# A change to a kernel

A Trainium2 kernel in Tile. Each change is traced through the code before it is run; then its result is given, and at the end why.

## The inputs

From the reference program:

~~~python
D_MODEL = 1024
BATCH = 1
SEQ = 512
DEPTH = 1
NSA_HEADS = 16
NSA_KV_GROUPS = 2
NSA_HEADS_PER_GROUP = NSA_HEADS // NSA_KV_GROUPS
NSA_HEAD_DIM = 64
CMP_BLOCK = 32
CMP_STRIDE = 16
CMP_HIDDEN = 256
SLC_BLOCK = 64
SLC_TOPN = 16
WINDOW = 512
Q_BLOCK = 128
ROPE_THETA = 500000.0
ROPE_DIM = NSA_HEAD_DIM // 4
FORCED_SCORE = 1.0e4
RET_HEADS = 8
RET_KEY_DIM = 64
RET_VAL_DIM = 128
RET_CHUNK = 128
RET_ROPE_THETA = 10000.0
D_FF = 2816
EPS = 1e-6
GN_EPS = 1e-5
NEG_INF = -1e30
NSA_Q_W = NSA_HEADS * NSA_HEAD_DIM
NSA_KV_W = NSA_KV_GROUPS * NSA_HEAD_DIM
NSA_GATE_W = 3 * NSA_HEADS
RET_QK_W = RET_HEADS * RET_KEY_DIM
RET_V_W = RET_HEADS * RET_VAL_DIM
IN_WIDTHS = (NSA_Q_W, NSA_KV_W, NSA_KV_W, NSA_KV_W, NSA_KV_W, NSA_KV_W, NSA_KV_W,
             NSA_GATE_W, RET_QK_W, RET_QK_W, RET_V_W, RET_V_W, 2 * D_MODEL)
D_IN = sum(IN_WIDTHS)
kernel_name = "hybrid_nsa_retention_macaron"
_drawn_inputs = setup_inputs
def setup_inputs(seed: int = 0) -> dict:
    key = jax.random.key(seed)
    ks = jax.random.split(key, 24)
    f32 = jnp.float32
    def w(k, shape, fan_in):
        return jax.random.normal(k, shape, f32) * (fan_in ** -0.5)
    def gain(k, shape):
        return 1.0 + 0.02 * jax.random.normal(k, shape, f32)
    L = DEPTH
    return {
        "x": jax.random.normal(ks[0], (BATCH, SEQ, D_MODEL), f32),
        "ffn1_norm": gain(ks[1], (L, D_MODEL)),
        "ffn1_w_gate": w(ks[2], (L, D_MODEL, D_FF), D_MODEL),
        "ffn1_w_up": w(ks[3], (L, D_MODEL, D_FF), D_MODEL),
        "ffn1_w_down": w(ks[4], (L, D_FF, D_MODEL), D_FF),
        "mix_norm": gain(ks[5], (L, D_MODEL)),
        "w_in": w(ks[6], (L, D_MODEL, D_IN), D_MODEL),
        "cmp_pos_emb": 0.1 * jax.random.normal(ks[7], (L, CMP_BLOCK, NSA_HEAD_DIM), f32),
        "cmp_k_w1": w(ks[8], (L, CMP_BLOCK * NSA_HEAD_DIM, CMP_HIDDEN), CMP_BLOCK * NSA_HEAD_DIM),
        "cmp_k_w2": w(ks[9], (L, CMP_HIDDEN, NSA_HEAD_DIM), CMP_HIDDEN),
        "cmp_v_w1": w(ks[10], (L, CMP_BLOCK * NSA_HEAD_DIM, CMP_HIDDEN), CMP_BLOCK * NSA_HEAD_DIM),
        "cmp_v_w2": w(ks[11], (L, CMP_HIDDEN, NSA_HEAD_DIM), CMP_HIDDEN),
        "ret_gn_gain": gain(ks[12], (L, RET_HEADS, RET_VAL_DIM)),
        "w_branch_nsa": w(ks[13], (L, NSA_Q_W, D_MODEL), NSA_Q_W),
        "w_branch_ret": w(ks[14], (L, RET_V_W, D_MODEL), RET_V_W),
        "w_out": w(ks[15], (L, D_MODEL, D_MODEL), D_MODEL),
        "ffn2_norm": gain(ks[16], (L, D_MODEL)),
        "ffn2_w_gate": w(ks[17], (L, D_MODEL, D_FF), D_MODEL),
        "ffn2_w_up": w(ks[18], (L, D_MODEL, D_FF), D_MODEL),
        "ffn2_w_down": w(ks[19], (L, D_FF, D_MODEL), D_FF),
        "final_norm": gain(ks[20], (D_MODEL,)),
    }
def setup_inputs(seed=0):
    import zlib
    import numpy as np
    out = dict(_drawn_inputs(seed))
    spreads = {}
    factors = {'ffn1_norm': 5.488,
     'mix_norm': 4.097,
     'cmp_pos_emb': 46.688,
     'ret_gn_gain': 23.187,
     'ffn2_norm': 20.517,
     'final_norm': 25.781}
    for name, (base, spread) in spreads.items():
        noise = np.random.default_rng([zlib.crc32(name.encode()), seed]).standard_normal(out[name].shape)
        drawn = base * np.exp(spread * noise) if base else spread * noise
        out[name] = __import__('jax').numpy.asarray(drawn.astype(out[name].dtype))
    for name, factor in factors.items():
        out[name] = (out[name] * factor).astype(out[name].dtype)
    return out
~~~

## The kernel

This version passes the check below. Parts that the changes do not touch are left out, as marked.

~~~python
import numpy as np
from contextlib import ExitStack
import concourse.bass as bass
import concourse.tile as tile
from concourse import mybir
from concourse.masks import make_identity
from concourse._compat import with_exitstack
F32 = mybir.dt.float32
F32R = mybir.dt.float32r
AF = mybir.ActivationFunctionType
ALU = mybir.AluOpType
AX = mybir.AxisListType
PSUM = bass.MemoryType.PSUM
W1, W2, W3 = 1, .6, .6
D = 1024
S = 512
NT = 4
ND = 8
DFF = 2816
NF = 22
EPS = 1e-6
GN_EPS = 1e-5
C_Q, C_KC, C_KW, C_QR, C_KR, C_VR, C_GR, C_GA, C_GB = 0, 1024, 1536, 1840, 2352, 2864, 3888, 4912, 5936
class Layer:
    def __init__(self, ctx, tc, a, out):
        self.ctx, self.tc, self.nc, self.a, self.out = ctx, tc, tc.nc, a, out
    def split(self, hi, lo, src, he="act", le="dve"):
        nc = self.nc
        if he == "act":
            nc.scalar.activation(hi, src, AF.Copy)
        elif he == "pool":
            nc.gpsimd.tensor_scalar(hi, src, 1.0, 1.0, op0=ALU.mult, op1=ALU.mult)
        else:
            nc.vector.tensor_copy(hi, src)
        eng = nc.vector if le == "dve" else nc.gpsimd
        eng.tensor_tensor(lo, src, hi.bitcast(F32), op=ALU.subtract)
    def wgroup(self, nk, W, parts, he="act", le="dve", ring=None, rb=None):
        nc = self.nc
        ring, rb = ring or self.ring, rb or self.rb
        raw = ring.tile([128, nk, W], F32, name="raw", bufs=rb[0])
        for off, ap in parts:
            w = ap.shape[-1]
            nc.sync.dma_start(out=raw[:, :, off:off + w], in_=ap)
        hi = ring.tile([128, nk, W], F32R, name="whi", bufs=rb[1])
        lo = ring.tile([128, nk, W], F32R, name="wlo", bufs=rb[2])
        self.split(hi, lo, raw, he, le)
        return hi, lo
    def mm3(self, ps, ah, al, bh, bl, start, stop):
        mm = self.nc.tensor.matmul
        mm(ps, ah, bh, start=start, stop=False)
        mm(ps, ah, bl, start=False, stop=False)
        mm(ps, al, bh, start=False, stop=stop)
    def dense_T(self, pool, c0s, nk, xh, xl, he="act", le="dve"):
        W = sum(n for _, n in c0s)
        kg = max(1, self.gw // W)
        ps = [pool.tile([128, 512], F32, name="mm") for _ in range(W // 128)]
        for k0 in range(0, nk, kg):
            n = min(kg, nk - k0)
            parts, off = [], 0
            for (src, c0), cn in c0s:
                parts.append((off, src[k0 * 128:(k0 + n) * 128, c0:c0 + cn].rearrange("(k p) c -> p k c", p=128)))
                off += cn
            hi, lo = self.wgroup(n, W, parts, he, le)
            for kk in range(n):
                k = k0 + kk
                for t in range(W // 128):
                    ts = slice(t * 128, t * 128 + 128)
                    self.mm3(ps[t], hi[:, kk, ts], lo[:, kk, ts], xh[k], xl[k], k == 0, k == nk - 1)
                yield 0.0054 * W
        return ps
    def dense_N(self, pool, w, c0, W, nk, xh, xl, he="act", le="dve"):
        kg = max(1, self.gw // W)
        per = 512 // W if W in (256, 512) else 1
        ps = [pool.tile([128, 512], F32, name="mm") for _ in range(NT // per)]
# ... lines 75 to 86 left out
    def run(gen):
        while True:
            try:
                next(gen)
            except StopIteration as e:
                return e.value
    def pull(self):
        while self.bg:
            try:
                return next(self.bg[0])
            except StopIteration:
                self.bg.pop(0)
        return None
    def need(self, there):
        while not there():
            assert self.pull() is not None
    def weave(self, main, bg, drain=False, scale=1.0):
        self.bg = bg
        credit = 0.0
        for amount in main:
            credit += amount * scale
            while credit > 0:
                c = self.pull()
                if c is None:
                    break
                credit -= c
        while drain and self.pull() is not None:
            pass
    def norm_prep(self, pool, gname, nat=False):
        nc = self.nc
        g = self.gains[gname]
        xh, xl = [], []
        ss = self.tmp.tile([128, S], F32, name="ss", bufs=1)
        for k in range(ND):
            h = self.xt.tile([128, S], F32R, name="xh", bufs=8)
            l = self.xt.tile([128, S], F32R, name="xl", bufs=8)
            nc.scalar.activation(h, self.xT[k], AF.Copy, scale=g[:, k:k + 1])
            nc.vector.scalar_tensor_tensor(l, self.xT[k], g[:, k:k + 1], h.bitcast(F32), op0=ALU.mult, op1=ALU.subtract)
            xh.append(h)
            xl.append(l)
            if k == 0:
                nc.scalar.activation(ss, self.xT[k], AF.Square)
            else:
                sq = self.tmp.tile([128, S], F32, name="sq", bufs=2)
                nc.scalar.activation(sq, self.xT[k], AF.Square)
                nc.gpsimd.tensor_tensor(ss, ss, sq, op=ALU.add)
        self.ss = ss
        return xh, xl
    def rstd(self, pool):
        nc = self.nc
        ss = self.ss
        ps = pool.tile([128, S], F32, name="mm")
        for t in range(NT):
            nc.tensor.matmul(ps[:, 2 * t:2 * t + 2], ss[:, t * 128:t * 128 + 128], self.ones[:, 0:2], start=t == 0, stop=t == NT - 1)
        sd = self.small.tile([128, NT], F32, name="sd", bufs=2)
        nc.scalar.activation(sd, ps[:, 0:2 * NT].rearrange("p (t o) -> p t o", o=2)[:, :, 0], AF.Sqrt, bias=self.eps, scale=1.0 / D)
        rn = self.small.tile([128, NT], F32, name="rn", bufs=2)
        nc.vector.reciprocal(rn, sd)
        ps2 = pool.tile([128, S], F32, name="mm")
        for t in range(NT):
            dg = self.small.tile([128, 128], F32, name="dg", bufs=2)
            nc.vector.tensor_scalar(dg, self.ident, rn[:, t:t + 1], None, op0=ALU.mult)
            nc.tensor.matmul(ps2[:, t * 128:t * 128 + 128], self.ones, dg, start=t == 0, stop=t == NT - 1)
        R = self.tmp.tile([128, S], F32, name="R", bufs=1)
        nc.scalar.activation(R, ps2, AF.Copy)
        return rn, R
    def ffn_act(self, pool, apool, wg, wu, xh, xl):
        nc = self.nc
        ah, al = [], []
        R = None
        for c in range(NF // 2):
            ps = self.run(self.dense_T(pool, [((wg, c * 256), 256), ((wu, c * 256), 256)], ND, xh, xl))
            if R is None:
                _, R = self.rstd(pool)
            for u in range(2):
                gt = apool.tile([128, S], F32, name="gt", bufs=2)
                nc.vector.tensor_tensor(gt, ps[u], R, op=ALU.mult)
                sg = apool.tile([128, S], F32, name="sg", bufs=2)
                nc.scalar.activation(sg, gt, AF.Silu)
                wr = apool.tile([128, S], F32, name="wr", bufs=2)
                nc.gpsimd.tensor_tensor(wr, sg, R, op=ALU.mult)
                av = apool.tile([128, S], F32, name="av", bufs=2)
                nc.vector.tensor_tensor(av, ps[2 + u], wr, op=ALU.mult)
                h = apool.tile([128, S], F32R, name="ah", bufs=NF)
                l = apool.tile([128, S], F32R, name="al", bufs=NF)
# ... lines 172 to 175 left out
    def ffn1(self):
        nc, a = self.nc, self.a
        with self.tc.tile_pool(name="ps1", bufs=8, space=PSUM, reuse_waits="tile") as pool, self.tc.tile_pool(name="ring1", bufs=1, reuse_waits="tile") as self.ring, self.tc.tile_pool(name="act1", bufs=1, reuse_waits="tile") as apool:
            self.rb, self.gw = (3, 2, 2), 1024
            for k in range(ND):
                self.xT.append(self.res.tile([128, S], F32, name="xT", bufs=8))
            for k in range(ND):
                ps = pool.tile([128, S], F32, name="mm")
# ... lines 184 to 193 left out
    def rope16(self, q, t_cc, t_ss, H, rows=128):
        nc = self.nc
        A = self.small.tile([128, 8, 16], F32, name="rA", bufs=3)[0:rows, 0:H, :]
        B = self.small.tile([128, 8, 16], F32, name="rB", bufs=3)[0:rows, 0:H, :]
        cc = t_cc.unsqueeze(1).broadcast_to([rows, H, 16])
        s1 = t_ss[:, 0:8].unsqueeze(1).broadcast_to([rows, H, 8])
        s2 = t_ss[:, 8:16].unsqueeze(1).broadcast_to([rows, H, 8])
        nc.vector.tensor_tensor(A, q[:, :, 0:16], cc, op=ALU.mult)
        nc.vector.tensor_tensor(B[:, :, 0:8], q[:, :, 8:16], s1, op=ALU.mult)
        nc.vector.tensor_tensor(B[:, :, 8:16], q[:, :, 0:8], s2, op=ALU.mult)
        nc.vector.tensor_tensor(q[:, :, 0:16], A, B, op=ALU.add)
    def transp4(self, pool, tag, srcs, dst, eng="act"):
        nc = self.nc
        ps = pool.tile([128, S], F32, name="tt", tag=tag)
        for t in range(NT):
            nc.tensor.matmul(ps[:, t * 128:t * 128 + 128], srcs[t], self.identR, start=t == 0, stop=t == NT - 1)
        if eng == "act":
            nc.scalar.activation(dst, ps, AF.Copy)
        else:
            nc.vector.tensor_copy(dst, ps)
    def kv_natural(self, pool, ps, rn, c0, W):
        nc = self.nc
        out = []
        for t in range(NT):
            o = self.st.tile([128, W], F32, name=f"kvn{c0}", bufs=4)
            nc.scalar.activation(o, ps[t][:, c0:c0 + W], AF.Copy, scale=rn[:, t:t + 1])
            out.append(o)
        return out
    def dup_natural(self, ps, rn):
        out = []
        for t in range(NT):
            o = self.m.tile([128, 4, 2, 64], F32, name="dup", tag="m", bufs=self.NM)
            src = ps[t][:, 0:256].rearrange("p (g d) -> p g d", d=64).unsqueeze(2).broadcast_to([128, 4, 2, 64])
            self.nc.scalar.activation(o, src, AF.Copy, scale=rn[:, t:t + 1])
            out.append(o)
        return out
    def heads_T(self, pool, nat, br):
        nc = self.nc
        hh, ll = [], []
        for t in range(NT):
            k = nat[t].rearrange("p (g d) -> p g d", g=2)
            self.rope16(k, self.nsa_cc[:, t, :], self.nsa_ss[:, t, :], 2)
            hl = self.m.tile([128, 2, 2, 2, 64], F32R, name="khl", tag="m", bufs=self.NM)
            h, l = hl[:, 0], hl[:, 1]
            kb = k.unsqueeze(2).broadcast_to([128, 2, 2, 64])
            nc.scalar.activation(h, kb, AF.Copy)
            nc.vector.tensor_tensor(l, kb, h.bitcast(F32), op=ALU.subtract)
            hh.append(h)
            ll.append(l)
            yield 0.5
        yield 1.5
        for g in range(2):
            th = self.m.tile([128, S], F32R, name="kTh", tag="m", bufs=self.NM)
            tl = self.m.tile([128, S], F32R, name="kTl", tag="m", bufs=self.NM)
            self.transp4(pool, "mm", [hh[t][:, g].rearrange("p a d -> p (a d)") for t in range(NT)], th)
            self.transp4(pool, "mm", [ll[t][:, g].rearrange("p a d -> p (a d)") for t in range(NT)], tl, "dve")
            self.kT[br, g] = (th, tl)
            yield 1.5
    def heads_V(self, nat, br):
        nc = self.nc
        v = self.m.tile([128, NT, 128], F32R, name="v0", tag="m", bufs=self.NM), self.m.tile([128, NT, 128], F32R, name="v1", tag="m", bufs=self.NM)
        for t in range(NT):
            for g in range(2):
                src = nat[t][:, g * 64:g * 64 + 64]
                nc.scalar.activation(v[g][:, t, 0:64], src, AF.Copy)
                nc.vector.tensor_tensor(v[g][:, t, 64:128], src, v[g][:, t, 0:64].bitcast(F32), op=ALU.subtract)
        for g in range(2):
            self.V[br, g] = v[g]
    def compress(self, pool, dup, which):
        nc, a = self.nc, self.a
        w1, w2 = a[f"cmp_{which}_w1"][0], a[f"cmp_{which}_w2"][0]
        mt = lambda shape, dt, name: self.m.tile(shape, dt, name=name, tag="m", bufs=self.NM)
        blk = [mt([128, 8, 2, 31], F32, "blk") for _ in range(2)]
        for g in range(2):
            ps = pool.tile([128, S], F32, name="mm")
            for t in range(NT):
                nc.tensor.transpose(ps[:, t * 128:t * 128 + 128], dup[t][:, g].rearrange("p a d -> p (a d)"), self.ident)
            TT = mt([128, S], F32, "TT")
# ... lines 272 to 279 left out
        for kh in range(2):
# ... lines 281 to 285 left out
        hk = self.st.tile([128, 2, 2, 32], F32, name="hk", bufs=1)
        nc.gpsimd.memset(hk, 0.0)
        ps = pool.tile([128, S], F32, name="mm")
# ... lines 289 to 294 left out
        hn = self.st.tile([62, 256], F32, name="hn", bufs=1)
        nc.scalar.activation(hn, ps[0:62, 0:256], AF.Gelu_apprx_tanh)
        ps = pool.tile([128, S], F32, name="mm")
# ... lines 298 to 301 left out
        w2r = self.st.tile([128, 2, 64], F32, name="w2r", bufs=1)
        nc.gpsimd.dma_start(out=w2r, in_=w2.rearrange("(k p) c -> p k c", p=128))
        w2h = self.st.tile([128, 2, 64], F32R, name="w2h", bufs=1)
        w2l = self.st.tile([128, 2, 64], F32R, name="w2l", bufs=1)
        self.split(w2h, w2l, w2r)
        yield 2.0
        if which == "k":
            hh = self.st.tile([128, 2, 64], F32R, name="hkh", bufs=1)
            hl = self.st.tile([128, 2, 64], F32R, name="hkl", bufs=1)
            self.split(hh, hl, hk.rearrange("p m g n -> p m (g n)"))
            ps = pool.tile([128, S], F32, name="mm")
            for m in range(2):
                self.mm3(ps[0:64, 0:64], hh[:, m], hl[:, m], w2h[:, m], w2l[:, m], m == 0, m == 1)
            kc = self.st.tile([64, 1, 64], F32, name="kc", bufs=1)
            nc.scalar.activation(kc[:, 0], ps[0:64, 0:64], AF.Copy)
            self.rope16(kc, self.cmp_cc, self.cmp_ss, 1, 64)
            h = self.st.tile([64, 2, 64], F32R, name="kch", bufs=1)
            l = self.st.tile([64, 2, 64], F32R, name="kcl", bufs=1)
# ... lines 320 to 324 left out
            for i, x in enumerate((h, l)):
                ps = pool.tile([128, S], F32, name="mm")
                nc.tensor.matmul(ps[:, 0:64], x.rearrange("p a d -> p (a d)"), self.identR[0:64, 0:64], start=True, stop=True)
                o = self.qs.tile([128, 2, 32], F32R, name=f"kcT{i}", bufs=1)
                nc.scalar.activation(o, ps[:, 0:64].rearrange("p (g n) -> p g n", g=2), AF.Copy)
                self.kcT.append(o)
        else:
            self.vcB = []
            for g in range(2):
                hb = self.st.tile([128, 2, 4, 32], F32, name="hb", bufs=2)
                nc.vector.tensor_copy(hb, hk[:, :, g].unsqueeze(2).broadcast_to([128, 2, 4, 32]))
                hh = self.st.tile([128, 2, 128], F32R, name="hvh", bufs=2)
                hl = self.st.tile([128, 2, 128], F32R, name="hvl", bufs=2)
                self.split(hh, hl, hb.rearrange("p m b n -> p m (b n)"))
                ps = pool.tile([128, S], F32, name="mm")
                for m in range(2):
                    self.mm3(ps[:, 0:64], hh[:, m], hl[:, m], w2h[:, m], w2l[:, m], m == 0, m == 1)
                vb = self.qs.tile([128, 4, 128], F32R, name=f"vcB{g}", bufs=1)
# ... lines 343 to 347 left out
    def q_quarter(self, pool, rn8, c, xh, xl, he="act", le="dve"):
        nc = self.nc
        ps = yield from self.dense_N(pool, self.a["w_in"][0], C_Q + c * 256, 256, ND, xh, xl, he, le)
        hl = []
        for t in range(NT):
            q = self.qs.tile([128, 4, 64], F32, name="qn", bufs=2)
            nc.scalar.activation(q.rearrange("p h d -> p (h d)"), ps[t], AF.Copy, scale=rn8[:, t:t + 1])
            self.rope16(q, self.nsa_cc[:, t, :], self.nsa_ss[:, t, :], 4)
            x = self.qs.tile([128, 4, 128], F32R, name="qhl", bufs=4)
# ... lines 357 to 360 left out
    def q_finish(self, tpool, tag, c):
        for h in range(4):
            qt = self.m.tile([128, S], F32R, name="qT", tag="m", bufs=self.NM)
            self.transp4(tpool, tag, [x[:, h] for x in self.qhl[c]], qt, "act" if h % 2 else "dve")
            self.qT[c * 4 + h] = qt
            yield 0.3
    def cmp_scores(self, g):
# ... lines 368 to 370 left out
        for i in range(NT):
            ps = self.psS.tile([128, 8, 32], F32, name="s")
# ... lines 373 to 376 left out
            sc = self.qs.tile([128, 8, 32], F32, name="sc", bufs=4)
# ... lines 378 to 380 left out
            mx = self.small.tile([128, 8], F32, name="cmx", bufs=2)
# ... lines 382 to 385 left out
            sm = self.small.tile([128, 8], F32, name="csm", bufs=2)
            nc.vector.tensor_reduce(sm, sc, op=ALU.add, axis=AX.X)
            nc.vector.tensor_scalar(sm, sm, 1e-20, None, op0=ALU.max)
            rc = self.small.tile([128, 8], F32, name="crc", bufs=2)
# ... lines 390 to 397 left out
        for b in range(2):
            ps = self.psS.tile([128, S], F32, name="t", tag="s")
            for i in range(NT):
                nc.tensor.transpose(ps[:, i * 128:i * 128 + 128], pcs[i][:, b * 4:b * 4 + 4].rearrange("p h n -> p (h n)"), self.ident)
            h = self.m.tile([128, S], F32R, name="pch", tag="m", bufs=self.NM)
            l = self.m.tile([128, S], F32R, name="pcl", tag="m", bufs=self.NM)
            self.split(h, l, ps)
            self.pcT.append((h, l))
            yield 1.0
    def scores(self, u):
# ... lines 408 to 410 left out
        self.need(lambda: h in self.qT)
        qs = self.qT[h][:, i * 128:i * 128 + 128]
        P = self.pp.tile([128, 2, S if i > 1 else 256], F32, name="P" + str(i // 2), bufs=2)
        nm = self.small.tile([128, 2], F32, name="nm", bufs=4)
        sm = self.small.tile([128, 2], F32, name="sm", bufs=4)
        for br in range(2):
            ps = self.psS.tile([128, S], F32, name="s")
            kh, kl = self.kT[br, g]
            nc.tensor.matmul(ps[:, 0:w], qs, kh[:, 0:w], start=True, stop=False)
            nc.tensor.matmul(ps[:, 0:w], qs, kl[:, 0:w], start=False, stop=False)
            nc.tensor.matmul(ps[:, w - 128:w], self.identR, self.diagR, start=False, stop=True)
            nc.vector.tensor_reduce(nm[:, br:br + 1], ps[:, 0:w], op=ALU.max, axis=AX.X, negate=True)
            nc.scalar.activation(P[:, br, 0:w], ps[:, 0:w], AF.Exp, bias=nm[:, br:br + 1], accum_out=sm[:, br:br + 1])
        nc.vector.tensor_scalar(sm, sm, 1e-20, None, op0=ALU.max)
        rc = self.small.tile([128, 2], F32, name="rc", bufs=4)
        nc.vector.reciprocal(rc, sm)
        for br in range(2):
            gate = self.sg[:, i, h * 3 + 1 + br:h * 3 + 2 + br]
            nc.gpsimd.tensor_scalar(P[:, br, 0:w], P[:, br, 0:w], rc[:, br:br + 1], gate, op0=ALU.mult, op1=ALU.mult)
        return P
    def values(self, u, P):
# ... lines 432 to 435 left out
        if i % 2 == 0:
            self.PT = [[self.pt.tile([128, nj, 256], F32R, name=n + str(half), bufs=2) for n in ("pth", "ptl")] for _ in range(2)]
        PT = self.PT
        c = slice((i % 2) * 128, (i % 2) * 128 + 128)
        for br in range(2):
            ps = self.psS.tile([128, S], F32, name="t", tag="s")
# ... lines 442 to 447 left out
        if half == 0:
            self.o = self.psO.tile([128, S], F32, name="o")
        o = self.o
        for br in range(2):
# ... lines 452 to 464 left out
        if h % 2 == 0:
            self.O = self.m.tile([128, S], F32, name="O", tag="m", bufs=self.NM)
# ... lines 467 to 469 left out
        if h % 2 == 1:
            oh = self.m.tile([128, S], F32R, name="Oh", tag="m", bufs=self.NM)
            ol = self.m.tile([128, S], F32R, name="Ol", tag="m", bufs=self.NM)
            self.split(oh, ol, self.O, "pool", "pool")
            self.oT.append((oh, ol))
    def attention(self):
        units = [(h, i) for h in range(16) for i in range(NT)]
        queue = []
        self.Y = 0.3
        for u in units + [None] * 2:
            if u:
                queue.append((u, self.scores(u)))
                yield self.Y
            if u in ((0, 1), (8, 2)):
                yield from self.cmp_scores(u[0] // 8)
            if len(queue) > 2 or not u:
                yield from self.values(*queue.pop(0))
                yield self.Y
    def ret_proj(self, pool, sc, c, xh, xl, he="act", le="dve"):
        nc = self.nc
        ps = yield from self.dense_N(pool, self.a["w_in"][0], C_QR + c * 256, 256, ND, xh, xl, he, le)
        for t0 in range(0, NT, 2):
            o = self.qs.tile([128, 2, 256], F32, name="rsp", bufs=2)
            for t in range(2):
                nc.scalar.activation(o[:, t], ps[t0 + t], AF.Copy, scale=sc[:, t0 + t:t0 + t + 1])
            nc.scalar.dma_start(out=self.rdram[c, :, t0:t0 + 2, :], in_=o)
    def rope64(self, x):
        nc = self.nc
        for t in range(NT):
            A = self.r1.tile([128, 4, 64], F32, name="roA", bufs=2)
            B = self.r1.tile([128, 4, 64], F32, name="roB", bufs=2)
            bt = lambda s: s[:, t].unsqueeze(1).broadcast_to([128, 4, s.shape[-1]])
            nc.vector.tensor_tensor(A, x[:, t], bt(self.ret_cc), op=ALU.mult)
            nc.gpsimd.tensor_tensor(B[:, :, 0:32], x[:, t, :, 32:64], bt(self.ret_ss[:, :, 0:32]), op=ALU.mult)
            nc.gpsimd.tensor_tensor(B[:, :, 32:64], x[:, t, :, 0:32], bt(self.ret_ss[:, :, 32:64]), op=ALU.mult)
            nc.vector.tensor_tensor(x[:, t], A, B, op=ALU.add)
    def ret_batch(self, b):
        nc = self.nc
        x = {}
        for n, c in (("q", b), ("k", 2 + b)):
            x[n] = self.r1.tile([128, NT, 4, 64], F32, name="r" + n, bufs=1)
            nc.gpsimd.dma_start(out=x[n].rearrange("p t h d -> p t (h d)"), in_=self.rdram[c])
            self.rope64(x[n])
            yield 6.0
        for hh in range(4):
            yield from self.ret_stage(b * 4 + hh, x["q"][:, :, hh], x["k"][:, :, hh])
    def ret_stage(self, h, q, k):
        nc = self.nc
        dec = self.r1.tile([128, S], F32, name="dec", bufs=2)
        nc.gpsimd.dma_start(out=dec, in_=self.a["c_decay"][h])
        v = self.m.tile([128, NT, 128], F32, name="rv", tag="m", bufs=self.NM)
        nc.gpsimd.dma_start(out=v, in_=self.rdram[4 + h // 2, :, :, h % 2 * 128:h % 2 * 128 + 128])
        mu = self.small.tile([128, NT], F32, name="mu", bufs=2)
# ... lines 523 to 525 left out
        vh = self.r1.tile([128, NT, 128], F32R, name="rvh", bufs=2)
        vl = self.r1.tile([128, NT, 128], F32R, name="rvl", bufs=2)
        self.split(vh, vl, v, "act", "pool")
        st = [self.r1.tile([128, NT, 2, 64], F32R, name=n, bufs=1) for n in ("rqh", "rql", "rkk")]
# ... lines 530 to 535 left out
        T = []
        for i in range(3):
            tt = self.r1.tile([128, S], F32R, name="rT" + str(i), bufs=2)
# ... lines 539 to 544 left out
    def ret_head(self, h, dec, T, vh, vl):
        nc = self.nc
        o = self.psO.tile([128, S], F32, name="ro")
        si = self.m.tile([128, S], F32, name="silu", tag="m", bufs=self.NM)
        nc.sync.dma_start(out=si, in_=self.gdram[h])
        for j in range(NT):
            w = S - 128 * j
            ps = self.psR.tile([128, S], F32, name="ra")
            kk = T[2][:, j * 128:j * 128 + 128]
            nc.tensor.matmul(ps[:, 0:w], kk, T[0][:, j * 128:], start=True, stop=False)
            nc.tensor.matmul(ps[:, 0:w], kk, T[1][:, j * 128:], start=False, stop=True)
            sd = self.r1.tile([128, S], F32, name="rsd", bufs=2)[:, 0:w]
            nc.vector.tensor_tensor(sd, ps[:, 0:w], dec[:, 0:w], op=ALU.mult)
            sh = self.r1.tile([128, S], F32R, name="rsh", bufs=2)[:, 0:w]
            sl = self.r1.tile([128, S], F32R, name="rsl", bufs=2)[:, 0:w]
            self.split(sh, sl, sd, "act", "pool" if j % 2 else "dve")
            if j:
                self.mm3(o[:, (j - 1) * 128:], vh[:, j - 1], vl[:, j - 1], *pv, j == 1, False)
            pv = sh, sl
            yield 1.8
        self.mm3(o[:, 384:], vh[:, 3], vl[:, 3], *pv, False, True)
        sq = self.tmp.tile([128, S], F32, name="sq", bufs=2)
        nc.scalar.activation(sq, o, AF.Square)
        yield 1.0
        ps = self.psR.tile([128, S], F32, name="ra")
        nc.tensor.matmul(ps, self.ones, sq, start=True, stop=True)
        sd = self.tmp.tile([128, S], F32, name="sq", bufs=2)
        nc.scalar.activation(sd, ps, AF.Sqrt, bias=self.gneps, scale=1.0 / 128)
        r = self.r1.tile([128, S], F32, name="rrec", bufs=2)
        nc.vector.reciprocal(r, sd)
        nc.vector.scalar_tensor_tensor(r, o, self.gng[:, h:h + 1], r, op0=ALU.mult, op1=ALU.mult)
        nc.gpsimd.tensor_tensor(r, r, si, op=ALU.mult)
        rh = self.m.tile([128, S], F32R, name="rh", tag="m", bufs=self.NM)
        rl = self.m.tile([128, S], F32R, name="rl", tag="m", bufs=self.NM)
        self.split(rh, rl, r, "act", "dve")
        self.rT.append((rh, rl))
        yield 2.0
    def gate(self, pool, c0, func, c, xh, xl):
        nc = self.nc
        ps = yield from self.dense_T(pool, [((self.a["w_in"][0], c0 + c * 512), 512)], ND, xh, xl)
        r = []
        for t in range(4):
            g = self.m.tile([128, S], F32, name="gate", tag="m", bufs=self.NM)
            nc.vector.tensor_tensor(g, ps[t], self.R, op=ALU.mult)
            nc.scalar.activation(g, g, func)
            r.append(g)
        return r
    def silu_spill(self, pool, c, xh, xl, he, le):
        nc = self.nc
        ps = yield from self.dense_T(pool, [((self.a["w_in"][0], C_GR + c * 256), 256)], ND, xh, xl, he, le)
        for t in range(2):
            o = self.qs.tile([128, S], F32, name="gsp", tag="rsp", bufs=2)
            nc.vector.tensor_tensor(o, ps[t], self.R, op=ALU.mult)
            nc.scalar.activation(o, o, AF.Silu)
            nc.scalar.dma_start(out=self.gdram[c * 2 + t], in_=o)
    def mix(self):
        nc, a, tc = self.nc, self.a, self.tc
        w_in = a["w_in"][0]
        dram = self.ctx.enter_context(tc.tile_pool(name="dram", bufs=1, space=bass.MemoryType.DRAM))
        self.rdram = dram.tile([8, 128, NT, 256], F32, name="rdram")
        self.gdram = dram.tile([8, 128, S], F32, name="gdram")
        xdram = dram.tile([ND, 128, S], F32, name="xdram")
        self.kT, self.V, self.qT, self.qhl, self.oT, self.rT, self.silu = {}, {}, {}, {}, [], [], []
        self.NM = 38
        tp = tc.tile_pool
        xh, xl = self.norm_prep(None, "mix_norm")
        for k in range(ND):
            nc.gpsimd.dma_start(out=xdram[k], in_=self.xT[k])
        self.res.release()
        with tp(name="ring3", bufs=1, reuse_waits="tile") as self.ring, tp(name="m", bufs=1, reuse_waits="tile") as self.m, tp(name="mc", bufs=1, reuse_waits="tile") as self.mc:
            self.rb, self.gw = (4, 3, 3), 512
            self.mix_consts()
            with tp(name="qs", bufs=1, reuse_waits="tile") as self.qs:
                with tp(name="st", bufs=1, reuse_waits="tile") as self.st, tp(name="ps3", bufs=8, space=PSUM, reuse_waits="tile") as pool:
                    psA = self.run(self.dense_N(pool, w_in, C_KC, 512, ND, xh, xl))
                    rn, self.R = self.rstd(pool)
                    rn8 = self.small.tile([128, NT], F32, name="rn8", bufs=1)
                    nc.vector.tensor_scalar(rn8, rn, 0.125, None, op0=ALU.mult)
                    dup = self.dup_natural(psA, rn)
                    natA = self.kv_natural(pool, psA, rn, 256, 256)
                    natB = []
                    self.sg = self.qs.tile([128, NT, 48], F32, name="sgn", bufs=1)
                    def part_b():
                        psB = yield from self.dense_N(pool, w_in, C_KW, 304, ND, xh, xl)
                        natB.extend(self.kv_natural(pool, psB, rn, 0, 256))
                        for t in range(NT):
                            nc.scalar.activation(self.sg[:, t, :], psB[t][:, 256:304], AF.Sigmoid, scale=rn[:, t:t + 1])
                    def prepare():
                        yield from self.compress(pool, [n[:, 0:2] for n in dup], "k")
                        yield from self.compress(pool, [n[:, 2:4] for n in dup], "v")
                        yield from self.heads_T(pool, [n[:, 0:128] for n in natA], 0)
                        self.heads_V([n[:, 128:256] for n in natA], 0)
                        yield 3.0
                        yield from self.heads_T(pool, [n[:, 0:128] for n in natB], 1)
                        self.heads_V([n[:, 128:256] for n in natB], 1)
                        yield 3.0
                    def q(c):
                        return self.q_quarter(pool, rn8, c, xh, xl, "act", "pool")
                    def g(c):
                        return self.silu_spill(pool, c, xh, xl, "act", "pool")
                    bg = [part_b(), q(0), g(0), self.q_finish(pool, "mm", 0), q(1), g(1), self.q_finish(pool, "mm", 1), g(2), g(3)]
                    self.weave(prepare(), bg, True, W1)
                with tp(name="psS", bufs=5, space=PSUM, reuse_waits="tile") as self.psS, \
                        tp(name="psO", bufs=1, space=PSUM, reuse_waits="tile") as self.psO, tp(name="psM", bufs=2, space=PSUM, reuse_waits="tile") as pool, \
                        tp(name="pt", bufs=1, reuse_waits="tile") as self.pt, tp(name="pp", bufs=1, reuse_waits="tile") as self.pp:
                    def q(c):
                        return self.q_quarter(pool, rn8, c, xh, xl, "pool", "pool")
                    def r(c):
                        return self.ret_proj(pool, rn8 if c < 2 else rn, c, xh, xl, "pool", "pool")
                    bg = [q(2), self.q_finish(self.psS, "s", 2), q(3), self.q_finish(self.psS, "s", 3), *[r(c) for c in range(8)]]
                    self.weave(self.attention(), bg, True, W2)
            self.r1 = tc.alloc_tile_pool(name="r1", bufs=1, reuse_waits="tile")
            with tp(name="psM4", bufs=4, space=PSUM, reuse_waits="tile") as pool, \
                    tp(name="psR", bufs=2, space=PSUM, reuse_waits="tile") as self.psR, tp(name="psO4", bufs=2, space=PSUM, reuse_waits="tile") as self.psO:
                oh, ol = [o[0] for o in self.oT], [o[1] for o in self.oT]
                mixed, gr = [], []
                def nsa(c):
                    ga = yield from self.gate(pool, C_GA, AF.Sigmoid, c, xh, xl)
                    ps = yield from self.dense_T(pool, [((a["w_branch_nsa"][0], c * 512), 512)], ND, oh, ol)
                    for t in range(4):
                        nc.vector.tensor_tensor(ga[t], ga[t], ps[t], op=ALU.mult)
                        mixed.append(ga[t])
                def ret_gate(c):
                    gr.extend((yield from self.gate(pool, C_GB, AF.Sigmoid, c, xh, xl)))
                self.ret_next = None
                def retention():
                    yield from self.ret_batch(0)
                    yield from self.ret_batch(1)
                    yield from self.ret_head(*self.ret_next)
                bg = [nsa(0), nsa(1), ret_gate(0), ret_gate(1)]
                self.weave(retention(), bg, True, W3)
                self.r1.release()
                self.res = tc.alloc_tile_pool(name="res2", bufs=1, side="right", reuse_waits="tile")
                self.xT = []
                for k in range(ND):
                    x = self.res.tile([128, S], F32, name="xT", bufs=8)
                    nc.gpsimd.dma_start(out=x, in_=xdram[k])
                    self.xT.append(x)
                rh, rl = [o[0] for o in self.rT], [o[1] for o in self.rT]
                mh, ml = [], []
                for c in range(2):
                    ps = self.run(self.dense_T(pool, [((a["w_branch_ret"][0], c * 512), 512)], ND, rh, rl))
                    for t in range(4):
                        k = c * 4 + t
                        nc.vector.tensor_tensor(gr[k], gr[k], ps[t], op=ALU.mult)
                        nc.gpsimd.tensor_tensor(gr[k], gr[k], mixed[k], op=ALU.add)
                        h = self.m.tile([128, S], F32R, name="mh", tag="m", bufs=self.NM)
                        l = self.m.tile([128, S], F32R, name="ml", tag="m", bufs=self.NM)
                        self.split(h, l, gr[k])
                        mh.append(h)
                        ml.append(l)
                for c in range(2):
                    ps = self.run(self.dense_T(pool, [((a["w_out"][0], c * 512), 512)], ND, mh, ml))
                    for t in range(4):
                        nc.vector.tensor_tensor(self.xT[c * 4 + t], self.xT[c * 4 + t], ps[t], op=ALU.add)
    def mix_consts(self):
        nc, a = self.nc, self.a
        def load(name, shape, src):
            t = self.mc.tile(shape, F32, name=name, bufs=1)
            nc.gpsimd.dma_start(out=t, in_=src)
            return t
        self.identR = self.mc.tile([128, 128], F32R, name="identR", bufs=1)
        nc.vector.tensor_copy(self.identR, self.ident)
        diag = load("diag", [128, 128], a["c_diag"])
        self.diagR = self.mc.tile([128, 128], F32R, name="diagR", bufs=1)
        nc.vector.tensor_copy(self.diagR, diag)
        self.nsa_cc = load("nsa_cc", [128, NT, 16], a["c_nsa_cc"])
        self.nsa_ss = load("nsa_ss", [128, NT, 16], a["c_nsa_ss"])
        self.ret_cc = load("ret_cc", [128, NT, 64], a["c_ret_cc"])
        self.ret_ss = load("ret_ss", [128, NT, 64], a["c_ret_ss"])
        self.cmp_cc = load("cmp_cc", [64, 16], a["c_cmp_cc"])
        self.cmp_ss = load("cmp_ss", [64, 16], a["c_cmp_ss"])
        self.cmp_add = load("cmp_add", [128, NT, 32], a["c_cmp_add"])
        self.cmp_mul = load("cmp_mul", [128, NT, 32], a["c_cmp_mul"])
        self.bmask = load("bmask", [128, 4], a["c_bmask"])
        self.posT = load("posT", [128, 16], a["cmp_pos_emb"][0].rearrange("(k t) d -> (t d) k", t=2))
        self.gng = load("gng", [128, 8], a["ret_gn_gain"][0].rearrange("h d -> d h"))
        self.gneps = self.mc.tile([128, 1], F32, name="gneps", bufs=1)
        nc.vector.memset(self.gneps, GN_EPS)
    def ffn2(self):
        nc, a = self.nc, self.a
        with self.tc.tile_pool(name="ps2", bufs=8, space=PSUM, reuse_waits="tile") as pool, self.tc.tile_pool(name="ring2", bufs=1, reuse_waits="tile") as self.ring, self.tc.tile_pool(name="act2", bufs=1, reuse_waits="tile") as apool:
# ... lines 727 to 729 left out
            xn = [[self.xt.tile([128, S], F32, name="xn", tag="xh", bufs=8) for _ in range(2)] for _ in range(NT)]
            for t in range(NT):
                for c in range(2):
                    ps = pool.tile([128, S], F32, name="mm")
# ... lines 734 to 736 left out
            fin = apool.tile([128, D], F32, name="fin", bufs=1)
            nc.sync.dma_start(out=fin, in_=a["final_norm"].rearrange("(o d) -> o d", o=1).broadcast_to([128, D]))
            sums = self.small.tile([128, NT, 2], F32, name="sums", bufs=1)
            for c in range(2):
                ps = self.run(self.dense_N(pool, a["ffn2_w_down"][0], c * 512, 512, NF, ah, al))
                for t in range(NT):
                    x = xn[t][c]
                    nc.vector.scalar_tensor_tensor(x, ps[t], 0.5, x, op0=ALU.mult, op1=ALU.add)
                    sq = self.tmp.tile([128, S], F32, name="sq", bufs=2)
                    nc.scalar.activation(sq, x, AF.Square, accum_out=sums[:, t, c:c + 1])
            for t in range(NT):
                ms = self.small.tile([128, 1], F32, name="ms", bufs=2)
                nc.vector.tensor_tensor(ms, sums[:, t, 0:1], sums[:, t, 1:2], op=ALU.add)
                sd = self.small.tile([128, 1], F32, name="sd1", bufs=2)
                nc.scalar.activation(sd, ms, AF.Sqrt, bias=self.eps, scale=1.0 / D)
                rr = self.small.tile([128, 1], F32, name="rr", bufs=2)
                nc.vector.reciprocal(rr, sd)
                for c in range(2):
                    cs = slice(c * 512, c * 512 + 512)
                    o = self.xt.tile([128, S], F32, name="o", tag="xl", bufs=8)
                    nc.vector.scalar_tensor_tensor(o, xn[t][c], rr, fin[:, cs], op0=ALU.mult, op1=ALU.mult)
                    nc.sync.dma_start(out=self.out[0, t * 128:t * 128 + 128, cs], in_=o)
    def setup(self):
        tc, nc, a, ctx = self.tc, self.nc, self.a, self.ctx
        self.const = ctx.enter_context(tc.tile_pool(name="const", bufs=1))
        self.small = ctx.enter_context(tc.tile_pool(name="small", bufs=2))
        self.res = tc.alloc_tile_pool(name="res1", bufs=1, side="right")
        self.xt = ctx.enter_context(tc.tile_pool(name="xt", bufs=1))
        self.tmp = ctx.enter_context(tc.tile_pool(name="tmp", bufs=1))
        self.xT = []
        self.xin = []
        for t in range(NT):
            xi = [self.xt.tile([128, S], F32, name="xin", tag="xh", bufs=8) for _ in range(2)]
# ... lines 770 to 772 left out
        self.ident = self.const.tile([128, 128], F32, name="ident")
        make_identity(nc, self.ident)
        self.ones = self.const.tile([128, 128], F32, name="ones")
        nc.vector.memset(self.ones, 1.0)
        self.eps = self.const.tile([128, 1], F32, name="eps")
        nc.vector.memset(self.eps, EPS)
        self.gains = {}
        for n in ("ffn1_norm", "mix_norm", "ffn2_norm"):
            g = self.const.tile([128, ND], F32, name=n)
# ... lines 782 to 784 left out
def layer_kernel(ctx: ExitStack, tc: tile.TileContext, a: dict, out: bass.AP):
    k = Layer(ctx, tc, a, out)
    k.setup()
    k.ffn1()
    k.mix()
    k.ffn2()
    k.res.release()
def constants():
    f = np.float32
    def rope(pos, rot, theta):
        half = rot // 2
        fr = f(theta) ** (-(np.arange(half, dtype=f) * f(2.0) / f(rot)))
        ang = pos.astype(f)[:, None] * fr.astype(f)[None, :]
        c, s = np.cos(ang.astype(np.float64)), np.sin(ang.astype(np.float64))
        return np.concatenate([c, c], 1).astype(f), np.concatenate([-s, s], 1).astype(f)
    def tok(x):
        return np.ascontiguousarray(x.reshape(NT, 128, -1).transpose(1, 0, 2))
# ... lines 802 to 807 left out
    cc, ss = rope(np.tile(np.arange(32) * 16 + 31, 2), 16, 500000.0)
# ... lines 809 to 820 left out
_INS = ["x", "ffn1_norm", "ffn1_w_gate", "ffn1_w_up", "ffn1_w_down", "mix_norm", "w_in", "cmp_pos_emb",
        "cmp_k_w1", "cmp_k_w2", "cmp_v_w1", "cmp_v_w2", "ret_gn_gain", "w_branch_nsa", "w_branch_ret", "w_out",
        "ffn2_norm", "ffn2_w_gate", "ffn2_w_up", "ffn2_w_down", "final_norm"]
def kernel(**inputs):
# ... lines 825 to 831 left out
    for n, v in given.items():
        v = np.ascontiguousarray(v)
        arrays[f"in_{n}_dram"] = v
        aps[n] = nc.dram_tensor(f"in_{n}_dram", v.shape, mybir.dt.from_np(v.dtype), kind="ExternalInput").ap()
    out = nc.dram_tensor("out_0_dram", (1, S, D), F32, kind="ExternalOutput").ap()
# ... lines 837 to 841 left out
~~~

## The check

Each version is built for the chip and then run in the instruction-level simulator with its race detector on. The run must end, and the outputs must be finite and agree with the reference within bounds. A version can fail by a data race, a semaphore race, a deadlock, NaN or inf, wrong values, a read of memory that it has not written, or a refusal by the build. The simulator fills memory that was never written with NaN and refuses most reads of bytes that still belong to an earlier tile. Tile gives a tile its slot at its first write; tiles of one tag take their slots in the order in which the code first writes them, while other ready work may be reordered; a deadlock over slots is found when the kernel is built.

## Change 1, to the kernel above

~~~diff
--- before.py
+++ after.py
@@ -243,11 +243,8 @@
             yield 0.5
         yield 1.5
         for g in range(2):
-            th = self.m.tile([128, S], F32R, name="kTh", tag="m", bufs=self.NM)
-            tl = self.m.tile([128, S], F32R, name="kTl", tag="m", bufs=self.NM)
-            self.transp4(pool, "mm", [hh[t][:, g].rearrange("p a d -> p (a d)") for t in range(NT)], th)
-            self.transp4(pool, "mm", [ll[t][:, g].rearrange("p a d -> p (a d)") for t in range(NT)], tl, "dve")
-            self.kT[br, g] = (th, tl)
+            self.transp4(pool, "mm", [hh[t][:, g].rearrange("p a d -> p (a d)") for t in range(NT)], self.kT[g][0][:, br])
+            self.transp4(pool, "mm", [ll[t][:, g].rearrange("p a d -> p (a d)") for t in range(NT)], self.kT[g][1][:, br], "dve")
             yield 1.5
     def heads_V(self, nat, br):
         nc = self.nc
@@ -413,14 +410,24 @@
         P = self.pp.tile([128, 2, S if i > 1 else 256], F32, name="P" + str(i // 2), bufs=2)
         nm = self.small.tile([128, 2], F32, name="nm", bufs=4)
         sm = self.small.tile([128, 2], F32, name="sm", bufs=4)
+        kh, kl = self.kT[g]
+        if i < 2:
+            ps = self.psS.tile([128, S], F32, name="s")
+            both = ps[:, 0:2 * w].rearrange("p (b k) -> p b k", b=2)
+            nc.tensor.matmul(both, qs, kh[:, :, 0:w], start=True, stop=False)
+            nc.tensor.matmul(both, qs, kl[:, :, 0:w], start=False, stop=True)
+            sc = [both[:, br] for br in range(2)]
+        else:
+            sc = []
+            for br in range(2):
+                ps = self.psS.tile([128, S], F32, name="s")
+                nc.tensor.matmul(ps[:, 0:w], qs, kh[:, br, 0:w], start=True, stop=False)
+                nc.tensor.matmul(ps[:, 0:w], qs, kl[:, br, 0:w], start=False, stop=True)
+                sc.append(ps[:, 0:w])
         for br in range(2):
-            ps = self.psS.tile([128, S], F32, name="s")
-            kh, kl = self.kT[br, g]
-            nc.tensor.matmul(ps[:, 0:w], qs, kh[:, 0:w], start=True, stop=False)
-            nc.tensor.matmul(ps[:, 0:w], qs, kl[:, 0:w], start=False, stop=False)
-            nc.tensor.matmul(ps[:, w - 128:w], self.identR, self.diagR, start=False, stop=True)
-            nc.vector.tensor_reduce(nm[:, br:br + 1], ps[:, 0:w], op=ALU.max, axis=AX.X, negate=True)
-            nc.scalar.activation(P[:, br, 0:w], ps[:, 0:w], AF.Exp, bias=nm[:, br:br + 1], accum_out=sm[:, br:br + 1])
+            pb = P[:, br, 0:w]
+            nc.vector.tensor_tensor_reduce(pb, sc[br], self.causal[:, S - w:], -1.0, 3e38, ALU.add, ALU.min, nm[:, br:br + 1])
+            nc.scalar.activation(pb, pb, AF.Exp, scale=-1.0, bias=nm[:, br:br + 1], accum_out=sm[:, br:br + 1])
         nc.vector.tensor_scalar(sm, sm, 1e-20, None, op0=ALU.max)
         rc = self.small.tile([128, 2], F32, name="rc", bufs=4)
         nc.vector.reciprocal(rc, sm)
@@ -605,7 +612,7 @@
         self.gdram = dram.tile([8, 128, S], F32, name="gdram")
         xdram = dram.tile([ND, 128, S], F32, name="xdram")
         self.kT, self.V, self.qT, self.qhl, self.oT, self.rT, self.silu = {}, {}, {}, {}, [], [], []
-        self.NM = 38
+        self.NM = 30
         tp = tc.tile_pool
         xh, xl = self.norm_prep(None, "mix_norm")
         for k in range(ND):
@@ -629,6 +636,8 @@
                         natB.extend(self.kv_natural(pool, psB, rn, 0, 256))
                         for t in range(NT):
                             nc.scalar.activation(self.sg[:, t, :], psB[t][:, 256:304], AF.Sigmoid, scale=rn[:, t:t + 1])
+                    for g in range(2):
+                        self.kT[g] = [self.qs.tile([128, 2, S], F32R, name=f"kT{g}{x}", bufs=1) for x in "hl"]
                     def prepare():
                         yield from self.compress(pool, [n[:, 0:2] for n in dup], "k")
                         yield from self.compress(pool, [n[:, 2:4] for n in dup], "v")
@@ -659,11 +668,16 @@
                 oh, ol = [o[0] for o in self.oT], [o[1] for o in self.oT]
                 mixed, gr = [], []
                 def nsa(c):
-                    ga = yield from self.gate(pool, C_GA, AF.Sigmoid, c, xh, xl)
                     ps = yield from self.dense_T(pool, [((a["w_branch_nsa"][0], c * 512), 512)], ND, oh, ol)
                     for t in range(4):
-                        nc.vector.tensor_tensor(ga[t], ga[t], ps[t], op=ALU.mult)
-                        mixed.append(ga[t])
+                        x = self.m.tile([128, S], F32, name="mixed", tag="m", bufs=self.NM)
+                        nc.scalar.activation(x, ps[t], AF.Copy)
+                        mixed.append(x)
+                def nsa_gate(c):
+                    ga = yield from self.gate(pool, C_GA, AF.Sigmoid, c, xh, xl)
+                    for t in range(4):
+                        x = mixed[c * 4 + t]
+                        nc.gpsimd.tensor_tensor(x, x, ga[t], op=ALU.mult)
                 def ret_gate(c):
                     gr.extend((yield from self.gate(pool, C_GB, AF.Sigmoid, c, xh, xl)))
                 self.ret_next = None
@@ -671,7 +685,7 @@
                     yield from self.ret_batch(0)
                     yield from self.ret_batch(1)
                     yield from self.ret_head(*self.ret_next)
-                bg = [nsa(0), nsa(1), ret_gate(0), ret_gate(1)]
+                bg = [nsa(0), nsa(1), nsa_gate(0), nsa_gate(1), ret_gate(0), ret_gate(1)]
                 self.weave(retention(), bg, True, W3)
                 self.r1.release()
                 self.res = tc.alloc_tile_pool(name="res2", bufs=1, side="right", reuse_waits="tile")
@@ -705,9 +719,9 @@
             return t
         self.identR = self.mc.tile([128, 128], F32R, name="identR", bufs=1)
         nc.vector.tensor_copy(self.identR, self.ident)
-        diag = load("diag", [128, 128], a["c_diag"])
-        self.diagR = self.mc.tile([128, 128], F32R, name="diagR", bufs=1)
-        nc.vector.tensor_copy(self.diagR, diag)
+        self.causal = self.mc.tile([128, S], F32, name="causal", bufs=1)
+        nc.gpsimd.memset(self.causal, 0.0)
+        nc.gpsimd.dma_start(out=self.causal[:, S - 128:], in_=a["c_diag"])
         self.nsa_cc = load("nsa_cc", [128, NT, 16], a["c_nsa_cc"])
         self.nsa_ss = load("nsa_ss", [128, NT, 16], a["c_nsa_ss"])
         self.ret_cc = load("ret_cc", [128, NT, 64], a["c_ret_cc"])
~~~

### Trace

1. The diff, in order.
 - `heads_T`: kT goes from eight "m" tiles to views `self.kT[g][x][:, br]`.
 - `scores`: for i < 2 one matmul pair fills `both` (2w columns of one "s" bank); otherwise one bank per branch. The diag matmul is gone. `tensor_tensor_reduce` on the vector engine adds `self.causal`, writes P and nm, and Exp then runs in place.
 - `NM`: 38 becomes 30 for tag "m" (2 KiB per slot).
 - `mix`: four kT tiles [128, 2, S] F32R in qs, bufs=1.
 - `nsa` now copies the branch product into new "m" tiles `mixed`. `nsa_gate` multiplies them later. bg has six generators.
 - `mix_consts`: `causal` [128, 512] replaces diag and diagR.

2. kT names. Is every tile written under the new key before it is read? `self.kT[g] = [...]` runs before `prepare()` is driven; `heads_T` with br 0 and 1 writes both halves for both g; `scores` reads `self.kT[g]`. The first weave runs `prepare()` to its end, so all eight writes precede attention in the code. The qs pool spans both inner `with` blocks. Names and lifetimes agree.

3. Shapes in `scores`. The code takes i = 0, 1 as the narrow case; P there is 256 wide, so w is 128 or 256, and 2w is at most 512 fp32, one 2 KiB bank. `kh[:, :, 0:w]` is [128, 2, w] and `both` is [128, 2, w]. With i = 3, w = 512 fills one bank per branch. The start matmul is the only one with start=True in its bank. The Trainium skill limits one output to one bank, which holds. The definition of w is left out.

4. Arithmetic. pb = -(s + causal), reduced by min into nm = -max(s + causal). Exp(-1·pb + nm) = exp(s + causal - max). The columns `causal[:, S - w:]` end in the 128 diag columns, for w = 128 exactly these, for w = 512 all of them. A masked entry becomes a huge positive pb, and Exp gives 0; no inf arises from a mask near 1e30, though the mask's values are in a left-out part. The vector engine reads one PSUM operand and one SBUF operand, within the one-PSUM-input rule. P is SBUF.

5. `causal`: the memset covers all 512 columns and the DMA then rewrites the last 128. Both writes are traced on one tile, so Tile orders write after write. Every byte is written before `scores`.

6. Space. kT adds 4 × 4 KiB = 16 KiB to qs, "m" loses 8 × 2 KiB = 16 KiB, and mc gains 2 KiB − 1 KiB = 1 KiB. The whole total cannot be formed, since several tiles are left out.

7. Slots of "m" in attention. kT took 8 slots there, and NM drops by 8, so the balance during the qs phases is unchanged. After qs closes, however, the kT tiles were already dead in the old code, and all 38 slots served the retention phase. That phase now has 30. What does it need?

8. Live "m" tiles when retention and its bg have ended, in the code's order:
 - rT: `ret_head` allocates `rh` and `rl` with tag "m"; eight heads give 16 tiles. Both `dense_T` calls on `w_branch_ret` (c = 0 and c = 1, nk = 8) read all of them, so the last read is at c = 1.
 - mixed: 8 tiles, read last by `nc.gpsimd.tensor_tensor(gr[k], gr[k], mixed[k], op=ALU.add)`, after the branch product.
 - gr: 8 tiles "gate", from `ret_gate(0)` and `ret_gate(1)`, read last by the split into mh, ml.
 The sum is 16 + 8 + 8 = 32. All 32 are first written, in code order, before the first `w_branch_ret` instruction. 32 exceeds 30; it fitted in 38.

9. Can reordering release a slot before the last two tiles need one? The order of the last first writes comes from the weave. Each bg generator costs 8 × 0.0054 × 512 = 22.1, six give 132.7. The printed yields of retention give per head 4 × 1.8 + 1 + 2 = 10.2 plus what `ret_stage` leaves out, and scale is .6, so bg very probably outlasts retention and the last tiles are gr[4..7] of `ret_gate(1)`.
 - 16 + 8 + 4 = 28 are held; gr[4] and gr[5] take slots 29 and 30. gr[6] and gr[7] wait.
 - Their first write is `nc.vector.tensor_tensor(g, ps[t], self.R, op=ALU.mult)`, so ps[2] and ps[3] of that gate keep two of the four psM4 banks.
 - A slot opens only by a mixed or gr release (rT later still). Both need `gr[0]` times ps[0] of `w_branch_ret`, c = 0, complete over k = 0..7.

10. Can that ps[0] complete with only two banks free? At W = 512 and gw = 512, kg = 1, so each k takes one whi and one wlo; rb = (4, 3, 3) gives three of each. New ps[0] and ps[1] take the two freed banks, and t = 0, 1 can run for k = 0, 1, 2. whi for k = 3 needs whi of k = 0 released, which needs its t = 2, 3 matmuls, which need the banks held by the gate's ps[2], ps[3]. Those need gr[6], gr[7] to get slots. The slots need ps[0] to finish at k = 7. The cycle closes.

11. If instead the last pair is head 7's rh, rl, the branch product needs them at k = 7 and can never finish, so nothing is released either. A mix of the two ends the same way: the missing tile is either an operand of the product or blocks its banks. The old nsa order has no part in this.

12. Other places. `nsa` before its gate: `mixed[4]` is written after the last oT reader, so oT's 16 slots come back. In `nsa_gate` gate tiles die after the GpSimd multiply, which has SBUF operands only. The psS pool has 5 banks, and two per unit for i ≥ 2 are released after the reduce. No PSUM read is left to Exp, so banks return sooner.

13. Weighing. Operand legality and values show no fault in the printed lines. The 32 tiles against 30 slots of "m" hold on every schedule, and the build's slot search would meet the cycle of steps 9 to 11 before anything runs. A space refusal cannot be excluded but has no printed support. The forecast is a deadlock over the "m" slots, found as the kernel is built.

Verdict before the run: it deadlocks (chance of passing: 7 in 100).

### Result

The version deadlocked.

~~~text
DeadlockException: Deadlock detected!
Tile gate_10335 (needed by I-10336, InstTensorTensor from kernel.py::595) is waiting for a slot of tag 'm' of pool 'm' (bufs=30); all of that tag's slots are held by gate_10169, gate_10172, gate_10175, gate_10178, gate_10329, gate_10332, mixed_8858, mixed_8860, mixed_8862, mixed_8864, mixed_9252, mixed_9254, mixed_9256, mixed_9258, rh_8742, rh_8913, rh_9072, rh_9349, rh_9508, rh_9667, rh_9846, rh_9947, rl_8743, rl_8914, rl_9073, rl_9350, rl_9509, rl_9668, rl_9847, rl_9948.
Tile whi_10421 (needed by I-10423, InstActivation from kernel.py::30) is waiting for a slot of tag 'whi' (without tag= or offset=, a tile's tag is its name) of pool 'ring3' (bufs=3); all of that tag's slots are held by whi_10367, whi_10385, whi_10403.
Tile mm_10363 (needed by I-10377, InstMatmult from kernel.py::50) is waiting for a slot of tag 'mm' (without tag= or offset=, a tile's tag is its name) of pool 'psM4' (bufs=4); all of that tag's slots are held by mm_10183, mm_10184, mm_10361, mm_10362.
Tile raw_10491 (needed by I-10492, InstDMACopy from kernel.py::43) is waiting for a slot of tag 'raw' (without tag= or offset=, a tile's tag is its name) of pool 'ring3' (bufs=4); all of that tag's slots are held by raw_10419, raw_10437, raw_10455, raw_10473.
If the tiles on a line above must be live at the same time, raise bufs= for their tag or give some of them another tag.
  line 851, in kernel: with _tile.TileContext(nc) as tc:
~~~

## Trying a fix

Steps 8 to 10 found it. The message's first line lists 6 gate, 8 mixed, 8 rh and 8 rl tiles: all 30 slots, with gate_10335 the seventh gr. mm_10183 and mm_10184 are the blocked gate banks; three whi tiles fill ring3. The repair must house 32 tiles.

~~~diff
--- before.py
+++ after.py
@@ -663,4 +663,5 @@
                     bg = [q(2), self.q_finish(self.psS, "s", 2), q(3), self.q_finish(self.psS, "s", 3), *[r(c) for c in range(8)]]
                     self.weave(self.attention(), bg, True, W2)
+            mx = tc.alloc_tile_pool(name="mx", bufs=1, reuse_waits="tile")
             self.r1 = tc.alloc_tile_pool(name="r1", bufs=1, reuse_waits="tile")
             with tp(name="psM4", bufs=4, space=PSUM, reuse_waits="tile") as pool, \
@@ -671,5 +672,5 @@
                     ps = yield from self.dense_T(pool, [((a["w_branch_nsa"][0], c * 512), 512)], ND, oh, ol)
                     for t in range(4):
-                        x = self.m.tile([128, S], F32, name="mixed", tag="m", bufs=self.NM)
+                        x = mx.tile([128, S], F32, name="mixed", bufs=8)
                         nc.scalar.activation(x, ps[t], AF.Copy)
                         mixed.append(x)
@@ -712,4 +713,5 @@
                     for t in range(4):
                         nc.vector.tensor_tensor(self.xT[c * 4 + t], self.xT[c * 4 + t], ps[t], op=ALU.add)
+            mx.release()
     def mix_consts(self):
         nc, a = self.nc, self.a
~~~

Tag m then holds 16 rT and 8 gr tiles, and at most 29 while mh and ml of c = 0 are written, so 30 suffice. The pool mx takes 16 KiB only after qs, pt and pp close; the printed r1 tiles add about 58 KiB, likely below the roughly 80 KiB those pools used. It opens below r1 and closes after it, in stack order. Values of the fused reduce remain unproven, the larger risk. Chance of passing: 83 in 100.

The patched version passed the check.

The run confirms that 30 slots of "m" suffice once `mx` holds mixed, and that space and values pass; it was not run on a chip. The patch cures the fault for the check, keeps `self.NM = 30` and gives up 16 KiB outside "m". "three whi tiles fill ring3" is too wide: they fill its tag whi. The gate banks are a likely reading, and "roughly 80 KiB" guesses at left-out lines.

## Why change 1 failed

The rule comes from the code and the message: a tag's slots must cover the tiles live at once, in every phase that uses the tag. Before the change the same 32 tiles existed, with the `ga` tiles serving as mixed, under `self.NM = 38`. There the slots of the kT tiles, dead after attention, were free again for the retention phase; with 30 slots that phase is two short.

On a chip. The build stops while the instructions are being ordered, so no program exists and nothing reaches a chip.

The trace in hindsight. Steps 8 to 10 decided it, and their count and cycle hold. Step 7 is too broad: its balance holds in attention only while all eight old kT tiles are live, and in the earlier qs phase, until `heads_T` writes kT, the old code had eight more slots of "m" for other tiles. The patched version passed with 30, so this did no harm. Step 9 rested partly on left-out `ret_stage` yields when it took the last tiles to be of `ret_gate(1)`. Its sum of the printed yields also missed the four `yield 6.0` of `ret_batch`, 24 in all; with them the printed sum, times .6, is about 63, still below 132.7. The result settles the order: all rh and rl are held and a gate tile waits. Step 4 left the mask values open and read the `tensor_tensor_reduce` semantics off the argument list; step 6 left the space total open. The patched version, which keeps those parts, passed, so they did not break the check. The alternative ending in step 11 was not run.

To carry over. When a change lowers a shared tag's bufs because some tiles moved out, count the tiles live at once in each later phase too. Here the moved tiles were already dead in the phase that needed the slots.
